# A change to a kernel

A Trainium2 kernel in raw Bass. Each change is traced through the code before it is run; then its result is given, and at the end why.

## The inputs

From the reference program:

~~~python
D_MODEL = 1024
BATCH = 1
SEQ = 128
DEPTH = 1
DEC_BATCH = 1
DEC_SEQ = 512
PAST_LEN = 256
GRID_W = 64
MIX_WIDTH = D_MODEL
ATTN_WIDTH = MIX_WIDTH // 2
N_HEADS = 8
HEAD_DIM = ATTN_WIDTH // N_HEADS
SGU_WIDTH = MIX_WIDTH - ATTN_WIDTH
SGU_GROUPS = 4
SGU_GROUP_DIM = SGU_WIDTH // SGU_GROUPS
CHUNK = 128
WIN_H_MAX = 8
WIN_W = 16
Q_BLOCK = 128
IN_WIDTH = 3 * ATTN_WIDTH + 2 * SGU_WIDTH
N_EXPERTS = 16
N_EXPERT_GROUPS = 4
EXPERTS_PER_GROUP = N_EXPERTS // N_EXPERT_GROUPS
TOP_K = 2
D_EXPERT = 256
EPS = 1e-6
NEG = -1e30
kernel_name = "hybrid_natten_sgu_moe_diffusion_step"
_drawn_inputs = setup_inputs
def setup_inputs(seed: int = 0) -> dict:
    key = jax.random.key(seed)
    ks = jax.random.split(key, 26)
    f32 = jnp.float32
    def nrm(k, shape, scale):
        return jax.random.normal(k, shape, f32) * scale
    D = D_MODEL
    kv_shape = (DEC_BATCH, DEPTH, PAST_LEN, N_HEADS, HEAD_DIM)
    return {
        "x_prompt": nrm(ks[0], (BATCH, SEQ, D), 1.0),
        "x_sample": nrm(ks[1], (DEC_BATCH, DEC_SEQ, D), 1.0),
        "cache_k": nrm(ks[2], kv_shape, 1.0),
        "cache_v": nrm(ks[3], kv_shape, 1.0),
        "c": nrm(ks[4], (DEC_BATCH, D), 1.0),
        "c_ctx": nrm(ks[5], (D,), 1.0),
        "w_ada": nrm(ks[6], (DEPTH, D, 6 * D), 0.5 * D ** -0.5),
        "b_ada": nrm(ks[7], (DEPTH, 6 * D), 0.02),
        "norm1_w": 1.0 + nrm(ks[8], (DEPTH, D), 0.02),
        "norm2_w": 1.0 + nrm(ks[9], (DEPTH, D), 0.02),
        "w_in": nrm(ks[10], (DEPTH, D, IN_WIDTH), D ** -0.5),
        "q_norm_w": 1.0 + nrm(ks[11], (DEPTH, HEAD_DIM), 0.02),
        "k_norm_w": 1.0 + nrm(ks[12], (DEPTH, HEAD_DIM), 0.02),
        "rpb": nrm(ks[13], (DEPTH, N_HEADS, 2 * WIN_H_MAX - 1, 2 * WIN_W - 1), 0.1),
        "w_sgu": nrm(ks[14], (DEPTH, SGU_GROUPS, CHUNK, CHUNK), CHUNK ** -0.5),
        "b_sgu": 1.0 + nrm(ks[15], (DEPTH, SGU_GROUPS, CHUNK), 0.1),
        "sgu_ln_w": 1.0 + nrm(ks[16], (DEPTH, SGU_GROUPS, SGU_GROUP_DIM), 0.02),
        "sgu_ln_b": nrm(ks[17], (DEPTH, SGU_GROUPS, SGU_GROUP_DIM), 0.02),
        "w_out": nrm(ks[18], (DEPTH, MIX_WIDTH, D), MIX_WIDTH ** -0.5),
        "w_router": nrm(ks[19], (D, N_EXPERTS), D ** -0.5),
        "b_router": nrm(ks[20], (N_EXPERTS,), 0.01),
        "w1": nrm(ks[21], (DEPTH, N_EXPERTS, D, D_EXPERT), D ** -0.5),
        "w3": nrm(ks[22], (DEPTH, N_EXPERTS, D, D_EXPERT), D ** -0.5),
        "w2": nrm(ks[23], (DEPTH, N_EXPERTS, D_EXPERT, D), D_EXPERT ** -0.5),
    }
def setup_inputs(seed=0):
    import zlib
    import numpy as np
    out = dict(_drawn_inputs(seed))
    spreads = {}
    factors = {'cache_k': 2.786,
     'norm1_w': 3.099,
     'q_norm_w': 29.331,
     'k_norm_w': 9.838,
     'rpb': 26.789,
     'sgu_ln_w': 22.547,
     'sgu_ln_b': 23.019,
     'norm2_w': 8.0,
     'b_sgu': 4.397,
     'b_router': 5.76}
    for name, (base, spread) in spreads.items():
        noise = np.random.default_rng([zlib.crc32(name.encode()), seed]).standard_normal(out[name].shape)
        drawn = base * np.exp(spread * noise) if base else spread * noise
        out[name] = __import__('jax').numpy.asarray(drawn.astype(out[name].dtype))
    for name, factor in factors.items():
        out[name] = (out[name] * factor).astype(out[name].dtype)
    return out
~~~

## The kernel

This version passes the check below. Parts that the changes do not touch are left out, as marked.

~~~python
from contextlib import ExitStack
import concourse.bass as bass
from concourse import mybir
F32 = mybir.dt.float32
F32R = mybir.dt.float32r
BF16 = mybir.dt.bfloat16
F16 = mybir.dt.float16
U32 = mybir.dt.uint32
I32 = mybir.dt.int32
ALU = mybir.AluOpType
ACT = mybir.ActivationFunctionType
X = mybir.AxisListType.X
P = 128
D = 1024
KD = D // P
GRID_W, GRID_H = 64, 8
HEADS, HD = 8, 64
AW = HEADS * HD
GROUPS = 4
TILES = 5
TOK = TILES * P
CTX, LAT = 0, 1
COLS = P // GRID_H
CACHE = 256
WIN_W, HALF_W = 16, 8
RPB_W = 2 * WIN_W - 1
RPB_H = 2 * GRID_H - 1
RPB_PAD = 16
RUN = (GRID_H - 1) * RPB_W + 3 * COLS
EXPERTS, EG, EPG = 16, 4, 4
DE = 256
MAX_BLOCKS = EXPERTS + 10
SHARED = EXPERTS // 2 - 1
POOL_TILES = 3
NEG = -1e30
EPS = 1e-6
CHUNK = KD * 512
RING = 4
COND = 32
LAT_DVE = 5
INNER, LEFT_EDGE, RIGHT_EDGE = 0, 3, 5
def build(nc, t_in, t_out):
# ... lines 43 to 46 left out
    with ctx:
        def sb(name, shape, dt=F32):
            return ctx.enter_context(nc.sbuf_tensor(name, shape, dt))
        def sb_both(name, n):
            with nc.sbuf_tensor(name, [P, n], F32) as plain:
                pass
            return plain, sb(name + "_r", [P, n], F32R)
        def sem(name):
            return ctx.enter_context(nc.semaphore(name))
        ada_rows = nc.dram_tensor("ada_rows", (6, 2, D), F32, kind="Internal").ap()
        h2_rows = nc.dram_tensor("h2_rows", (TOK, D), F32, kind="Internal").ap()
        slot_out = nc.dram_tensor("slot_out", (MAX_BLOCKS * P, D), F32, kind="Internal").ap()
# ... lines 59 to 77 left out
        att_lo = vvr_r[:, :].rearrange("p (k n) -> p k n", k=4)
# ... lines 79 to 92 left out
        cv = cc[:, 4 * CACHE:].rearrange("p (t n) -> p t n", t=2)
        g1b = cc[:, :].rearrange("p (c n) -> p c n", c=2)
        xt, xt_r = sb_both("xt", 2 * D)
        w2_raw, w2_lo = (cc, xt), (cc_r, xt_r)
        junk = xt[:, 0:D]
        probs = [xt[:, s * 640:(s + 1) * 640] for s in range(2)]
        win = [xt[:, 1280 + s * 384:1280 + (s + 1) * 384] for s in range(2)]
        po, po_r = sb_both("po", 2 * D)
        pT = [po[:, s * 640:(s + 1) * 640].rearrange("p (j n) -> p j n", j=5) for s in range(2)]
        o_row = po[:, 1280:1280 + AW]
        hgT_hi, hgT_lo = [[a.rearrange("p (k n) -> p k n", k=KD) for a in ab] for ab in (
            (po_r[:, 0:D], hu_r[:, 6 * D:7 * D]), (po_r[:, D:2 * D], big_r[:, 5 * CHUNK:5 * CHUNK + D]))]
        h2T = po[:, 0:D].rearrange("p (k n) -> p k n", k=KD)
        rs, rs_r = sb_both("rs", 4 * 512)
        raw = [rs[:, s * 512:(s + 1) * 512] for s in range(2)]
        sq = [rs[:, (2 + s) * 512:(3 + s) * 512] for s in range(2)]
        y_sb = rs[:, 0:D]
        hidT_hi, hidT_lo = [rs_r[:, D + i * DE:D + (i + 1) * DE].rearrange("p (k n) -> p k n", k=2) for i in range(2)]
        wr_sb = sb("wr_sb", [P, KD, EXPERTS])
        ada_s = sb("ada_s", [P, D])
        masks = {m: ada_s[:, i * P:(i + 1) * P] for i, m in enumerate(("left", "right", "from", "upto", "both"))}
        x1_part = [xt[:, D + s * 512:D + (s + 1) * 512] for s in range(2)]
        def sg_hi(j, t):
            if j < 3:
                return rs_r[:, j * TOK + t * P:j * TOK + (t + 1) * P]
            return rs_r[:, 3 * TOK:3 * TOK + P] if t == 0 else hu_r[:, 56 * P + (t - 1) * P:56 * P + t * P]
# ... lines 119 to 124 left out
        ident = sb("ident", [P, P])
        ones = sb("ones", [P, P])
        before = sb("before", [P, P], BF16)
# ... lines 128 to 130 left out
        at = [0]
        def cut(n, shape=None, dt=F32):
            a = small[:, at[0]:at[0] + n]
            at[0] += n
            a = a if dt == F32 else a.bitcast(dt)
            return a if shape is None else a.rearrange(shape[0], **shape[1])
# ... lines 137 to 156 left out
        both = cut((TILES + 1) * EXPERTS // 2).bitcast(BF16)
        idx1 = [cut(1, None, U32) for _ in range(2)]
        r_at = [0]
        def rcut(n):
            a = norms[:, r_at[0]:r_at[0] + n]
            r_at[0] += n
            return a
        banks = [ctx.enter_context(nc.psum_tensor(f"bank{i}", [P, 512], F32)) for i in range(8)]
# ... lines 165 to 170 left out
        fold_ready, ada1_done, bias_zeroed, rows_ready = [sem(n) for n in (
            "fold_ready", "ada1_done", "bias_zeroed", "rows_ready")]
# ... lines 173 to 180 left out
        sg_hi_ready, sg_lo_ready, aT_lo_ready = [sem(n) for n in ("sg_hi_ready", "sg_lo_ready", "aT_lo_ready")]
# ... lines 182 to 185 left out
        bm_ready, scored, win_ready, nmax_ready, exp_done, pT_done, pT_dve, pT_act = [sem(n) for n in (
            "bm_ready", "scored", "win_ready", "nmax_ready", "exp_done", "pT_done", "pT_dve", "pT_act")]
        pv_done, o_ready, aT_done, aT_copied = [sem(n) for n in ("pv_done", "o_ready", "aT_done", "aT_copied")]
# ... lines 189 to 215 left out
        def user_before(key, slot):
            for other, s, hi in reversed(chunks[:[c[0] for c in chunks].index(key)]):
                if slot in (s, hi):
                    return other
            return None
# ... lines 221 to 223 left out
        def tile_rows(prompt, sample, t):
            return prompt if t == 0 else sample[(t - 1) * P:t * P]
# ... lines 226 to 233 left out
            n0 = min(n for n, p in enumerate(proj) if p[0] == in_order[i - 1])
            for piece, t in enumerate((1, 2, 3, 3)):
                split_at.setdefault(n0 + t, []).append((i, piece))
        def positions(ap, t):
            if t == 0:
                return ap[..., 0:P]
            return ap[..., P + t - 1:TOK:4]
        steps = [(t, h) for t in range(TILES) for h in range(HEADS)]
        ada_first = (2, 20)
        ada_at = {first + k: (g, k) for g, first in enumerate(ada_first) for k in range(KD)}
        ada_ends = {first + KD - 1: g for g, first in enumerate(ada_first)}
        def span(t):
            i = t - 1
            lo, hi = max(i - 1, 0), min(i + 1, 3)
            return lo, hi - lo + 1, (LEFT_EDGE if i == 0 else RIGHT_EDGE if i == 3 else INNER)
        def key_tiles(t):
            return 1 if t == 0 else span(t)[1] + 2
        def used(key):
            kind, j = key
            if kind == "ada":
                return (ada1_done, j + 1) if j < 4 else (ada_done, j // 4)
            if kind == "in":
                return proj_done, max(n for n, p in enumerate(proj) if p[0] == j) + 1
            return wout_done, TILES * (j + 1)
        TE = TILES * EXPERTS
# ... lines 259 to 281 left out
        def _(sp):
            def store_rows(g):
                sp.wait_ge(rows_ready, g + 1)
                for q in range(4):
                    v, half = 2 + 2 * g + q // 2, q % 2
                    sp.dma_start(ada_rows[v, :, half * 512:(half + 1) * 512],
                                 ada_s[32 * q:32 * q + 2, g * 512:(g + 1) * 512]).then_inc(row_out, 16)
            for t in range(TILES):
                sp.dma_start(x_sb[:, t, :], tile_rows(x_prompt, x_sample, t)).then_inc(x_in[t], 16)
            for key, slot, _ in chunks:
                kind, j = key
                if (kind, j) == ("ada", 4):
                    sp.wait_ge(zero_ready, 1)
                    fill = slot_out[EXPERTS * P:].rearrange("(p b) (v n) -> p (b v) n", p=P, n=256)
                    sp.dma_start(fill, zero[:].unsqueeze(1).to_broadcast((P, fill.shape[1], 256))).then_inc(
                        slots_zeroed, 16)
                last = user_before(key, slot)
# ... lines 299 to 305 left out
            def load13(b, v, e=None):
                if not (isinstance(b, int) and b == 0):
                    sp.wait_ge(w13_lo_ready, 2 * b - 1 + v)
                src = (w1, w3)[v]
                src = src[b].rearrange("(p k) f -> p (k f)", k=KD) if e is None else src[bass.ds(e, 1)].rearrange(
                    "e (p k) f -> p (e k f)", k=KD)
                sp.dma_start(w13_raw[v], src).then_inc(w13_in[v], 16)
            def load2(b, p, e=None):
                if not (isinstance(b, int) and b < 2):
                    sp.wait_ge(y_done, b - 1)
                src = w2[b].rearrange("(p k) n -> p (k n)", k=2) if e is None else w2[bass.ds(e, 1)].rearrange(
                    "e (p k) n -> p (e k n)", k=2)
                sp.dma_start(w2_raw[p][:, :], src).then_inc(w2_in[p], 16)
# ... lines 319 to 353 left out
        def _(pool):
            steps_done = [0]
            def link(ins):
                steps_done[0] += 1
                ins.then_inc(pool_step, 1)
                pool.wait_ge(pool_step, steps_done[0])
            nc.gpsimd.memset(zero[:], 0.0).then_inc(zero_ready, 1)
            nc.gpsimd.memset(ones[:], 1.0).then_inc(ones_ready, 1)
            nc.gpsimd.memset(ones_b[:], 1.0).then_inc(ones_ready, 1)
            nc.gpsimd.memset(both, 0.0).then_inc(ones_ready, 1)
# ... lines 364 to 392 left out
            def mask(name, rel, side, src):
                first = GRID_H * COLS * rel
                link(nc.gpsimd.affine_select(
                    out=masks[name], in_=src, pattern=[[side * GRID_H, COLS], [0, GRID_H]],
                    compare_op=ALU.is_ge, fill=NEG,
                    base=(first + GRID_H * HALF_W + GRID_H - 1) if side > 0 else GRID_H * (HALF_W - 1) - first,
                    channel_multiplier=-side))
# ... lines 400 to 435 left out
            pool.wait_ge(scored, len(steps))
            pool.wait_ge(pv_done, len(steps))
            for cnd in range(2):
                pool.dma_start(g1b[:, cnd, :], ada_rows[2, cnd].partition_broadcast(P)).then_inc(g1_in, 16)
            for t in range(TILES):
                pool.dma_start(x_sb[:, t, :], tile_rows(x_prompt, x_sample, t)).then_inc(x_again, 16)
            pool.wait_ge(win_ready, len(steps) - HEADS)
            for cnd in range(2):
                for v in range(3):
                    pool.dma_start(bc[:, v, cnd, :], ada_rows[3 + v, cnd].partition_broadcast(P)).then_inc(bc_in, 16)
            for out, step, base, per_row in ((desc, -1, EXPERTS, 0), (iota_b, 1, 0, 0), (iota_p, 1, 0, 0),
                                             (first_slot, P, 0, 0), (next_blk, -P, P * (EXPERTS - 1), 0),
                                             (tokid, P, 0, 1)):
                nc.gpsimd.iota(out, pattern=[[step, out.shape[1]]], base=base, channel_multiplier=per_row,
                               allow_small_or_imprecise_dtypes=True).then_inc(bm_ready, 1)
            for t in range(TILES):
                pool.wait_ge(ms2_ready, t + 1)
                nc.gpsimd.tensor_tensor(xr[:, t:t + 1], xms[:, t:t + 1], mhalf[:, 0:1], ALU.pow).then_inc(n_rstd2, 1)
            pool.wait_ge(hot_b_ready, 1)
            nc.gpsimd.tensor_tensor(hot_bt.rearrange("p (t b) -> p t b", t=TILES),
                                    hot_b.rearrange("p (t b) -> p t b", t=TILES),
                                    tokid.unsqueeze(2).to_broadcast((P, TILES, 56)), ALU.mult).then_inc(hot_b_ready, 1)
            pool.wait_ge(h2_out[0], 16 * 3)
            pool.wait_ge(h2_out[1], 16 * 2)
            pool.wait_ge(table_ready, 1)
            more = pool.value_load(ebi[0:1, 27:28], min_val=SHARED, max_val=MAX_BLOCKS // 2 - 1)
            def hold(i):
                nc.gpsimd.tensor_tensor(held[:, i:i + 1], mhalf[:, 0:1], mhalf[:, 0:1], ALU.mult)
            def gather(b, p):
                nc.gpsimd.tensor_copy(idx1[p], gidx[:, bass.ds(b, 1)]).then_inc(idx_ready, 1)
                pool.wait_ge(idx_ready, b + 1)
                hold(p)
                nc.gpsimd.indirect_dma_start(out=hg[p], out_offset=None, in_=h2_rows,
                                             in_offset=bass.IndirectOffsetOnAxis(ap=idx1[p], axis=0)
                                             ).then_inc(hg_in[p], 16)
# ... lines 471 to 488 left out
        def _(act):
# ... lines 490 to 497 left out
            def copy_xT(t):
                act.wait_ge(xT_done, t + 1)
                nc.scalar.activation(hT[:, 0:4, t * P:(t + 1) * P], banks[2 * (t % 3)][:].rearrange(
                    "p (k n) -> p k n", n=P), ACT.Copy).then_inc(xT_act, 1)
            for t in range(TILES):
                act.wait_ge(x_in[t], 16)
# ... lines 504 to 508 left out
            def split_hi(key, piece, ready):
                if piece == 0:
                    act.wait_ge(ring_in[slot_of[key]], 16 * nth_of[key])
                    last = user_before(key, hi_slot[key])
                    if last:
                        act.wait_ge(*used(last))
                ks = slice(2 * piece, 2 * piece + 2)
                nc.scalar.activation(ring_r[hi_slot[key]][:, ks, :], ring[slot_of[key]][:, ks, :],
                                     ACT.Copy).then_inc(ready, 1)
            for piece in range(4):
                split_hi(("in", 0), piece, win_hi)
# ... lines 520 to 525 left out
            for n, (_, kind, t) in enumerate(proj):
# ... lines 527 to 535 left out
                if kind in ("q", "k"):
                    nc.scalar.activation(sq[i % 2], out[:], ACT.Square).then_inc(raw_ready, 1)
                    nc.scalar.activation(raw[i % 2], out[:], ACT.Copy).then_inc(proj_out, 1)
                elif kind == "v":
                    nc.scalar.activation(v_sb[:, t, :], out[:], ACT.Copy).then_inc(proj_out, 1)
                elif kind == "gv":
                    nc.scalar.activation(raw[i % 2], out[:], ACT.Gelu_apprx_tanh).then_inc(proj_out, 1)
# ... lines 543 to 554 left out
            def softmax(n):
                t, h = steps[n]
                bank = 2 * (n % 2)
                nk = key_tiles(t)
                act.wait_ge(nmax_ready, n + 1)
                if n >= 2:
                    act.wait_ge(pT_done, n - 1)
                if h == 0 and t >= 2:
                    act.wait_ge(o_ready, t - 1)
                w = 0
                if t:
                    w = span(t)[1] * P
                    nc.scalar.activation(probs[n % 2][:, 0:w], win[n % 2][:, 0:w], ACT.Exp, bias=nmax[:, n % 2:n % 2 + 1],
                                         accum_out=sums[:, t % 2, h, 0:1]).then_inc(act_step, 1)
                    src = banks[bank + 1][:, 0:CACHE]
                else:
                    src = banks[bank + 1][:, 0:P]
                nc.scalar.activation(probs[n % 2][:, w:nk * P], src, ACT.Exp, bias=nmax[:, n % 2:n % 2 + 1],
                                     accum_out=sums[:, t % 2, h, 1:2]).then_inc(exp_done, 1)
            def copy_pT(n):
                t, h = steps[n]
                k4 = min(key_tiles(t), 3)
                act.wait_ge(pT_done, n + 1)
                if n >= 2:
                    act.wait_ge(pv_done, n - 1)
                nc.scalar.activation(pT[n % 2][:, 0:k4, :], banks[4][:, 0:k4 * P].rearrange("p (j n) -> p j n", n=P),
                                     ACT.Copy).then_inc(pT_act, 1)
            def copy_aT(t):
                act.wait_ge(aT_done, t + 1)
                nc.scalar.activation(cat_r[:, 0:4, t * P:(t + 1) * P],
                                     banks[4][:].rearrange("p (j n) -> p j n", n=P), ACT.Copy).then_inc(aT_copied, 1)
            def round_sg(j):
                if j == 0:
                    act.wait_ge(sgu_out, TILES)
                row = catT[:, 4 + j, :]
                if j < 3:
                    nc.scalar.activation(rs_r[:, j * TOK:(j + 1) * TOK], row, ACT.Copy).then_inc(sg_hi_ready, 1)
                else:
                    nc.scalar.activation(sg_hi(j, 0), row[:, 0:P], ACT.Copy)
                    nc.scalar.activation(hu_r[:, 56 * P:60 * P], row[:, P:], ACT.Copy).then_inc(sg_hi_ready, 1)
            for n in range(len(steps) + 2):
                if n < len(steps):
                    softmax(n)
                if 1 <= n <= len(steps):
                    copy_pT(n - 1)
                if n in (2, 3, 4, 5):
                    round_sg(n - 2)
                if 36 <= n < 40:
                    split_hi(("out", 0), n - 36, wout_hi)
                if n >= 2 and steps[n - 2][1] == HEADS - 1:
                    copy_aT(steps[n - 2][0])
            for piece in range(4):
                split_hi(("out", 1), piece, wout_hi)
            nc.scalar.activation(warm[:, 0:1], mhalf[:, 0:1], ACT.Sigmoid)
            for t in range(TILES):
                act.wait_ge(x1_ready, TILES + t + 1)
                nc.scalar.activation(junk, x_sb[:, t, :], ACT.Square, accum_out=xss[:, t:t + 1]).then_inc(ss2_ready, 1)
                act.wait_ge(ss2_ready, t + 1)
                act.wait_ge(h2T_done, t + 1)
                if t:
                    act.wait_ge(z_done, t)
                nc.scalar.activation(h2T[:, 0:4, :], banks[4][:].rearrange("p (j n) -> p j n", n=P),
                                     ACT.Copy).then_inc(h2T_act, 1)
            act.wait_ge(z_done, TILES)
            nc.scalar.activation(scores_s, banks[6][:, 0:TILES * EXPERTS], ACT.Sigmoid).then_inc(s_ready, 1)
            nc.scalar.activation(warm[:, 1:2], mhalf[:, 0:1], ACT.Silu)
            def w13_rounded(b, v, p):
                act.wait_ge(w13_in[v], 16 * b + 16)
                if not (isinstance(b, int) and b < 2):
                    act.wait_ge(w13_done, b - 1)
                nc.scalar.activation(w13_hi[p][:, v, :], w13_raw[v], ACT.Copy).then_inc(w13_hi_ready, 1)
            def w2_rounded(b, p, nth):
                act.wait_ge(w2_in[p], 16 * nth)
                if not (isinstance(b, int) and b < 2):
                    act.wait_ge(y_done, b - 1)
                nc.scalar.activation(w2_hi[p], w2_raw[p][:, :], ACT.Copy).then_inc(w2_hi_ready, 1)
            def hgT_rounded(b, p):
                act.wait_ge(hgT_done, b + 1)
                if not (isinstance(b, int) and b < 2):
                    act.wait_ge(w13_done, b - 1)
                for half in range(2):
                    nc.scalar.activation(hgT_hi[p][:, 4 * half:4 * half + 4, :], banks[4 + half][:].rearrange(
                        "p (j n) -> p j n", n=P), ACT.Copy).then_inc(hgT_hi_ready, 1)
            def hidT_rounded(b):
                act.wait_ge(hidT_done, b + 1)
                if not (isinstance(b, int) and b == 0):
                    act.wait_ge(y_done, b)
                nc.scalar.activation(hidT_hi, banks[3][:, 0:2 * P].rearrange("p (j n) -> p j n", n=P),
                                     ACT.Copy).then_inc(hidT_hi_ready, 1)
            def silu(b):
                act.wait_ge(w13_done, b + 1)
                if not (isinstance(b, int) and b == 0):
                    act.wait_ge(hid_ready, b)
                nc.scalar.activation(sil, banks[6][:, 0:DE], ACT.Silu).then_inc(silu_done, 1)
            def store(b, p):
                act.wait_ge(y_done, b + 1)
                if not (isinstance(b, int) and b == 0):
                    act.wait_ge(y_stored, 16 * b + 16)
                for n in range(2):
                    nc.scalar.activation(y_sb[:, n * 512:(n + 1) * 512], y_banks[p][n][:], ACT.Copy).then_inc(y_act, 1)
                act.wait_ge(y_act, 2 * b + 4)
                rows_ = slot_out[b * P:(b + 1) * P] if isinstance(b, int) else slot_out[bass.ds(b * P, P)]
                act.dma_start(rows_, y_sb).then_inc(y_stored, 16)
            def act_block(b, p, nth):
                w13_rounded(b + 2, 0, p)
                hgT_rounded(b + 2, p)
                w13_rounded(b + 2, 1, p)
                hidT_rounded(b)
                if not (isinstance(b, int) and b == 0):
                    store(b - 1, 1 - p)
                silu(b + 1)
                w2_rounded(b + 1, 1 - p, nth)
# ... lines 667 to 693 left out
            for t in range(TILES):
                act.wait_ge(back_in[t], 32)
                nc.scalar.activation(y_fin[t], y_in[t][0], ACT.Copy, scale=gates[:, 0, t:t + 1]).then_inc(fin_first, 1)
            act.wait_ge(new_out, 32)
        @block.vector
        def _(dve):
            done = [0]
            def link(ins):
                done[0] += 1
                ins.then_inc(dve_step, 1)
                dve.wait_ge(dve_step, done[0])
            V = nc.vector
            def copy_xT(t):
                dve.wait_ge(xT_done, t + 1)
                V.tensor_copy(hT[:, 4:8, t * P:(t + 1) * P], banks[2 * (t % 3) + 1][:].rearrange(
                    "p (k n) -> p k n", n=P)).then_inc(xT_dve, 1)
# ... lines 710 to 721 left out
            def split_lo(key, piece, made, ready):
                dve.wait_ge(*made)
                ks = slice(2 * piece, 2 * piece + 2)
                slot = slot_of[key]
                V.tensor_tensor(ring_r[slot][:, ks, :], ring[slot][:, ks, :],
                                ring_r[hi_slot[key]][:, ks, :].bitcast(F32), ALU.subtract).then_inc(ready, 1)
# ... lines 728 to 730 left out
            for v in range(2):
# ... lines 732 to 741 left out
                else:
                    link(V.tensor_tensor(colA, col, b, ALU.add))
                    link(V.tensor_scalar(colA, colA, 1.0, None, ALU.add))
                    V.tensor_tensor(colA, colA, n1w.unsqueeze(2).to_broadcast((P, KD, 2)), ALU.mult).then_inc(cols_ready, 1)
            dve.wait_ge(cols_ready, 2)
            dve.wait_ge(xT_act, TILES)
# ... lines 748 to 800 left out
            def copy_nT(i):
                _, kind, t = proj[rows[i]]
                dve.wait_ge(nT_done, i + 1)
                V.tensor_copy((qT if kind == "q" else kT)[:, :, t * P:(t + 1) * P],
                              banks[4 + i % 2][:].rearrange("p (j n) -> p j n", n=P)).then_inc(nT_copied, 1)
            def split_next(n):
                for i, piece in split_at.get(n, ()):
                    split_lo(("in", in_order[i]), piece, (win_hi, 4 * i + piece + 1), win_lo)
# ... lines 809 to 817 left out
            for t in range(TILES):
# ... lines 819 to 822 left out
                V.tensor_tensor(positions(catT[:, 4:8, :], t), s, positions(uT, t), ALU.mult).then_inc(sgu_out, 1)
            def rest_sg(j):
                dve.wait_ge(sg_hi_ready, j + 1)
                if j < 3:
                    V.tensor_tensor(cat_r[:, 4 + j, :], catT[:, 4 + j, :], rs_r[:, j * TOK:(j + 1) * TOK].bitcast(F32),
                                    ALU.subtract).then_inc(sg_lo_ready, 1)
                else:
                    V.tensor_tensor(cat_r[:, 7, 0:P], catT[:, 7, 0:P], sg_hi(3, 0).bitcast(F32),
                                    ALU.subtract).then_inc(sg_lo_ready, 1)
                    V.tensor_tensor(cat_r[:, 7, P:], catT[:, 7, P:], hu_r[:, 56 * P:60 * P].bitcast(F32),
                                    ALU.subtract).then_inc(sg_lo_ready, 1)
            def rest_aT(t):
                if t == 0:
                    dve.wait_ge(bias_ready, 14)
                dve.wait_ge(aT_copied, t + 1)
                ts = slice(t * P, (t + 1) * P)
                V.tensor_tensor(att_lo[:, :, ts], banks[4][:].rearrange("p (j n) -> p j n", n=P),
                                cat_r[:, 0:4, ts].bitcast(F32), ALU.subtract).then_inc(aT_lo_ready, 1)
            def ada_group(g):
                dve.wait_ge(row_in, 16 * 8)
                dve.wait_ge(bias_ready, 14)
                dve.wait_ge(ada_done, g + 1)
                out = ada_s[:, g * 512:(g + 1) * 512]
                if g == 0:
                    V.tensor_tensor(out, banks[7][:], bias_q[g], ALU.add).then_inc(rows_ready, 1)
                    return
                dve.wait_ge(n2_in, 32)
                link(V.tensor_tensor(out, banks[7][:], bias_q[g], ALU.add))
                V.scalar_tensor_tensor(out[0:64], out[0:64], 1.0, n2_q[0:64], ALU.add,
                                       ALU.mult).then_inc(rows_ready, 1)
            def largest(n):
                t, h = steps[n]
                bank = 2 * (n % 2)
                p = n % 2
                dve.wait_ge(scored, n + 1)
                if t == 0:
                    link(V.tensor_reduce(m_ctx[:, p:p + 1], banks[bank + 1][:, 0:P], X, ALU.max))
                    V.tensor_scalar(nmax[:, p:p + 1], m_ctx[:, p:p + 1], -1.0, None, ALU.mult).then_inc(nmax_ready, 1)
                    return
                _, nt, piece = span(t)
                dve.wait_ge(bias_ready, {1: 4, 4: 14}.get(t, 10))
                V.tensor_tensor_reduce(out=win[p][:, 0:nt * P], in0=banks[bank][:, 0:nt * P],
                                       in1=bm[:, h, piece:piece + nt, :].rearrange("p v n -> p (v n)"),
                                       scale=1.0, scalar=-3e38, op0=ALU.add, op1=ALU.max,
                                       accum_out=m_win[:, p:p + 1]).then_inc(win_ready, 1)
                link(V.tensor_reduce(m_ctx[:, p:p + 1], banks[bank + 1][:, 0:CACHE], X, ALU.max))
                dve.wait_ge(win_ready, n - HEADS + 1)
                V.tensor_scalar(nmax[:, p:p + 1], m_ctx[:, p:p + 1], m_win[:, p:p + 1], -1.0, ALU.max,
                                ALU.mult).then_inc(nmax_ready, 1)
            def copy_pT(n):
                t, h = steps[n]
                nk = key_tiles(t)
                dve.wait_ge(pT_done, n + 1)
                if nk > 3:
                    if n >= 2:
                        dve.wait_ge(pv_done, n - 1)
                    V.tensor_copy(pT[n % 2][:, 3:nk, :], banks[5][:, 0:(nk - 3) * P].rearrange(
                        "p (j n) -> p j n", n=P)).then_inc(pT_dve, 1)
            def normalise(t):
                dve.wait_ge(exp_done, HEADS * (t + 1))
                if t:
                    dve.wait_ge(act_step, HEADS * t)
                    link(V.tensor_tensor(rsum, sums[:, t % 2, :, 0], sums[:, t % 2, :, 1], ALU.add))
                    link(V.reciprocal(rsum, rsum))
                else:
                    link(V.reciprocal(rsum, sums[:, 0, :, 1]))
                dve.wait_ge(pv_done, HEADS * (t + 1))
                if t:
                    dve.wait_ge(aT_done, t)
                V.tensor_tensor(o_row.rearrange("p (h d) -> p h d", h=HEADS),
                                banks[6][:].rearrange("p (h d) -> p h d", h=HEADS),
                                rsum.unsqueeze(2).to_broadcast((P, HEADS, HD)), ALU.mult).then_inc(o_ready, 1)
            for n in range(len(steps) + 2):
                if n < len(steps):
                    largest(n)
                if 1 <= n <= len(steps):
                    copy_pT(n - 1)
                if n - 1 in ada_ends:
                    ada_group(ada_ends[n - 1])
                if n >= 2 and steps[n - 2][1] == HEADS - 1:
                    normalise(steps[n - 2][0])
                    rest_aT(steps[n - 2][0])
                if n in (3, 4, 5, 6):
                    rest_sg(n - 3)
                if 37 <= n < 41:
                    split_lo(("out", 0), n - 37, (wout_hi, n - 36), wout_lo)
            for piece in range(4):
                split_lo(("out", 1), piece, (wout_hi, 5 + piece), wout_lo)
            dve.wait_ge(g1_in, 32)
            dve.wait_ge(new_out, 32)
            def second_norm(t):
                cnd = LAT if t else CTX
                dve.wait_ge(ss2_ready, t + 1)
                V.tensor_scalar(xms[:, t:t + 1], xss[:, t:t + 1], 1.0 / D, EPS, ALU.mult, ALU.add).then_inc(ms2_ready, 1)
                dve.wait_ge(n_rstd2, t + 1)
                if t >= 2:
# ... lines 919 to 940 left out
            def b3(a, n, w):
                return a.rearrange("p (t e) -> p t e", t=n)
            def wide(a, n, w):
                return a.unsqueeze(2).to_broadcast((P, n, w))
# ... lines 945 to 954 left out
            def first_largest(hot, val, n, t1, best, order):
                v3, h3, o3 = b3(val, TILES, n), b3(hot, TILES, n), b3(t1, TILES, n)
                link(V.tensor_reduce(best, v3, X, ALU.max))
                link(V.tensor_tensor(o3, v3, wide(best, TILES, n), ALU.is_ge))
                link(V.tensor_tensor(o3, o3, order.unsqueeze(1).to_broadcast((P, TILES, n)), ALU.mult))
                link(V.tensor_reduce(best, o3, X, ALU.max))
                link(V.tensor_tensor(h3, o3, wide(best, TILES, n), ALU.is_equal))
# ... lines 962 to 990 left out
            V.tensor_tensor(hot_b.rearrange("p (s b) -> p s b", s=10), wide(blk_u, 10, 28),
                            iota_b.unsqueeze(1).to_broadcast((P, 10, 28)), ALU.is_equal).then_inc(hot_b_ready, 1)
            link(V.tensor_scalar(place_u, slot_u, P - 1, None, ALU.bitwise_and))
            for half in range(2):
                ss = slice(5 * half, 5 * half + 5)
                V.tensor_tensor(hot_s.rearrange("p (s n) -> p s n", s=10)[:, ss], wide(place_u[:, ss], 5, P),
                                iota_p.unsqueeze(1).to_broadcast((P, 5, P)), ALU.is_equal).then_inc(hot_ready, 1)
            link(V.tensor_tensor(cmp_e.rearrange("p (b e) -> p b e", e=EXPERTS), wide(iota_b[:, 0:12], 12, EXPERTS),
                                 bend.unsqueeze(1).to_broadcast((P, 12, EXPERTS)), ALU.is_ge))
# ... lines 1000 to 1017 left out
            def w13_rest(b, v, p):
                dve.wait_ge(w13_hi_ready, 2 * b + v + 1)
                V.tensor_tensor(w13_lo[p][:, v, :], w13_raw[v], w13_hi[p][:, v, :].bitcast(F32),
                                ALU.subtract).then_inc(w13_lo_ready, 1)
            def w2_rest(b, p):
                dve.wait_ge(w2_hi_ready, b + 1)
                V.tensor_tensor(w2_lo[p][:, :], w2_raw[p][:, :], w2_hi[p].bitcast(F32),
                                ALU.subtract).then_inc(w2_lo_ready, 1)
            def hgT_rest(b, p):
                for half in range(2):
                    dve.wait_ge(hgT_hi_ready, 2 * b + half + 1)
                    ks = slice(4 * half, 4 * half + 4)
                    V.tensor_tensor(hgT_lo[p][:, ks, :], banks[4 + half][:].rearrange("p (j n) -> p j n", n=P),
                                    hgT_hi[p][:, ks, :].bitcast(F32), ALU.subtract).then_inc(hgT_lo_ready, 1)
            def hidT_rest(b):
                dve.wait_ge(hidT_hi_ready, b + 1)
                V.tensor_tensor(hidT_lo, banks[3][:, 0:2 * P].rearrange("p (j n) -> p j n", n=P),
                                hidT_hi.bitcast(F32), ALU.subtract).then_inc(hidT_lo_ready, 1)
            def hidden(b, p):
                dve.wait_ge(silu_done, b + 1)
                V.tensor_tensor(hid[p], banks[6][:, DE:2 * DE], sil, ALU.mult).then_inc(hid_ready, 1)
            def dve_block(b, p):
                w2_rest(b, p)
                w13_rest(b + 2, 0, p)
                hgT_rest(b + 2, p)
                hidT_rest(b)
                w13_rest(b + 2, 1, p)
                hidden(b + 1, 1 - p)
# ... lines 1046 to 1071 left out
                    dve.wait_ge(fin_moe, t + 1)
                    V.tensor_tensor(f, f, x_sb[:, t, :], ALU.add).then_inc(fin_last, 1)
        @block.tensor
        def _(pe):
            T = nc.tensor
            def arrived(key):
                slot = slot_of[key]
                pe.wait_ge(ring_in[slot], 16 * nth_of[key])
                return ring[slot]
            def three(out, lhs, rhs, start, stop):
                T.matmul(out, lhs[0], rhs[0], start=start, stop=False)
                T.matmul(out, lhs[0], rhs[1], start=False, stop=False)
                return T.matmul(out, lhs[1], rhs[0], start=False, stop=stop)
            def ada(j):
                w = arrived(("ada", j))
                if j >= 2:
                    pe.wait_ge(ada_copied, j - 1)
                for k in range(KD):
                    q = k % 4
                    ins = T.matmul(banks[6 + j % 2][32 * q:32 * (q + 1), :], silT[:, k, :], w[:, k, :],
                                   start=(k < 4), stop=(k >= 4))
                ins.then_inc(ada1_done, 1)
# ... lines 1094 to 1117 left out
            def norm_T(i):
                pe.wait_ge(raw_normed, i + 1)
                if i >= 2:
                    pe.wait_ge(nT_copied, i - 1)
                for j in range(4):
                    ins = T.transpose(banks[4 + i % 2][:, j * P:(j + 1) * P], raw[i % 2][:, j * P:(j + 1) * P], ident[:])
                ins.then_inc(nT_done, 1)
# ... lines 1125 to 1152 left out
            pe.wait_ge(norms_in, 96)
            pe.wait_ge(nT_copied, 2 * TILES)
            for t in range(TILES):
                if t >= 2:
                    pe.wait_ge(sgu_out, t - 1)
                for g in range(GROUPS):
                    ins = T.matmul(banks[4 + t % 2][:, g * P:(g + 1) * P], vv[:, t, g * P:(g + 1) * P],
                                   wsT[:, g * P:(g + 1) * P], start=True, stop=True)
                ins.then_inc(sgu_done, 1)
            def ada_part(g, k):
                if k == 0 and g:
                    pe.wait_ge(rows_ready, g)
                for q in range(4):
                    w = arrived(("ada", 4 + 4 * g + q))
                    ins = T.matmul(banks[7][32 * q:32 * (q + 1), :], silT[:, k, :], w[:, k, :], start=(k == 0),
                                   stop=(k == KD - 1))
                if k == KD - 1:
                    ins.then_inc(ada_done, 1)
            def scores(n):
                t, h = steps[n]
                hp, lo = h // 2, HD * (h % 2)
                bank = 2 * (n % 2)
                if n >= 2:
                    pe.wait_ge(exp_done, n - 1)
                q = qT[lo:lo + HD, hp, t * P:(t + 1) * P]
                if t == 0:
                    T.matmul(banks[bank + 1][:, 0:P], q, kT[lo:lo + HD, hp, 0:P], start=True,
                             stop=True).then_inc(scored, 1)
                    return
                first, nt, _ = span(t)
                T.matmul(banks[bank][:, 0:nt * P], q, kT[lo:lo + HD, hp, (1 + first) * P:(1 + first + nt) * P],
                         start=True, stop=True)
                T.matmul(banks[bank + 1][:, 0:CACHE], q, ckT[lo:lo + HD, hp, :], start=True,
                         stop=True).then_inc(scored, 1)
            def prob_T(n):
                t, h = steps[n]
                pe.wait_ge(exp_done, n + 1)
                if t:
                    pe.wait_ge(act_step, n - HEADS + 1)
                if n >= 1:
                    pe.wait_ge(pT_act, n)
                    if dve_copies(n - 1):
                        pe.wait_ge(pT_dve, dve_copies(n - 1))
                if n >= 2 and steps[n - 2][1] == HEADS - 1:
                    att_T(steps[n - 2][0])
                    pe.wait_ge(aT_lo_ready, steps[n - 2][0] + 1)
                for j in range(key_tiles(t)):
                    bank, at_ = (4, j) if j < 3 else (5, j - 3)
                    ins = T.transpose(banks[bank][:, at_ * P:(at_ + 1) * P], probs[n % 2][:, j * P:(j + 1) * P], ident[:])
                ins.then_inc(pT_done, 1)
            def dve_copies(n):
                return sum(key_tiles(steps[m][0]) > 3 for m in range(n + 1))
            def values(n):
                t, h = steps[n]
                pe.wait_ge(pT_act, n + 1)
                if dve_copies(n):
                    pe.wait_ge(pT_dve, dve_copies(n))
                if h == 0 and t:
                    pe.wait_ge(o_ready, t)
                lo = h * HD
                nk = key_tiles(t)
                for j in range(nk):
                    if t == 0:
                        v = v_sb[:, 0, lo:lo + HD]
                    elif j < nk - 2:
                        v = v_sb[:, 1 + span(t)[0] + j, lo:lo + HD]
                    else:
                        v = cv[:, j - (nk - 2), lo:lo + HD]
                    ins = T.matmul(banks[6][:, lo:lo + HD], pT[n % 2][:, j, :], v, start=(j == 0),
                                   stop=(j == nk - 1))
                ins.then_inc(pv_done, 1)
            def att_T(t):
                pe.wait_ge(o_ready, t + 1)
                for j in range(4):
                    ins = T.transpose(banks[4][:, j * P:(j + 1) * P], o_row[:, j * P:(j + 1) * P], ident[:])
                ins.then_inc(aT_done, 1)
            pe.wait_ge(cache_in, 64)
            pe.wait_ge(sgu_out, TILES)
            scores(0)
            for n in range(len(steps)):
                if n + 1 < len(steps):
                    scores(n + 1)
                if n in ada_at:
                    ada_part(*ada_at[n])
                prob_T(n)
                if n:
                    values(n - 1)
            values(len(steps) - 1)
            att_T(TILES - 1)
            pe.wait_ge(exp_done, len(steps))
            pe.wait_ge(aT_lo_ready, TILES)
            pe.wait_ge(sg_lo_ready, GROUPS + 1)
            def router(t):
                pe.wait_ge(h2_ready, t + 1)
                if t:
                    pe.wait_ge(h2T_act, t)
                    pe.wait_ge(h2T_dve, t)
                hrow = h2[t % 2].rearrange("p (c k) -> p k c", k=KD)
                for k in range(KD):
# ... lines 1252 to 1291 left out
            def token_T(b, p, nth):
                pe.wait_ge(hg_in[p], 16 * nth)
                if not (isinstance(b, int) and b == 0):
                    pe.wait_ge(hgT_lo_ready, 2 * b)
                hrow = hg[p].rearrange("p (c k) -> p k c", k=KD)
                for k in range(KD):
                    ins = T.transpose(banks[4 + k // 4][:, (k % 4) * P:(k % 4 + 1) * P], hrow[:, k, :], ident[:])
                ins.then_inc(hgT_done, 1)
# ... lines 1300 to 1312 left out
            def hidden_T(b, p):
                pe.wait_ge(hid_ready, b + 1)
                if not (isinstance(b, int) and b == 0):
                    pe.wait_ge(hidT_lo_ready, b)
                hrow = hid[p].rearrange("p (c k) -> p k c", k=2)
                for k in range(2):
                    ins = T.transpose(banks[3][:, k * P:(k + 1) * P], hrow[:, k, :], ident[:])
                ins.then_inc(hidT_done, 1)
            def down(b, p):
                pe.wait_ge(hidT_lo_ready, b + 1)
                pe.wait_ge(w2_lo_ready, b + 1)
                if not (isinstance(b, int) and b < 2):
                    pe.wait_ge(y_act, 2 * b)
                for n in range(2):
                    for k in range(2):
                        fs = slice(k * D + n * 512, k * D + (n + 1) * 512)
                        ins = three(y_banks[p][n][:], (hidT_hi[:, k, :], hidT_lo[:, k, :]),
                                    (w2_hi[p][:, fs], w2_lo[p][:, fs]), k == 0, k == 1)
                ins.then_inc(y_done, 1)
            def pe_block(b, p, nth):
                token_T(b + 2, p, nth)
                up(b + 1, 1 - p, 0)
                hidden_T(b, p)
                up(b + 1, 1 - p, 1)
                down(b, p)
# ... lines 1338 to 1353 left out
_INS = ("x_prompt", "x_sample", "cache_kt", "cache_v", "c", "c_ctx", "w_ada", "b_ada", "norm1_w", "norm2_w", "w_in",
        "q_norm_w", "k_norm_w", "rpb_runs", "w_sgu_t", "b_sgu", "ln_w", "ln_b", "w_out", "w_router", "b_router", "w1",
        "w3", "w2")
_OUTS = (("y_prompt", (P, D)), ("y_sample", (4 * P, D)), ("new_k", (P, AW)), ("new_v", (P, AW)))
def kernel(x_prompt, x_sample, cache_k, cache_v, c, c_ctx, w_ada, b_ada, norm1_w, norm2_w, w_in, q_norm_w, k_norm_w,
# ... lines 1359 to 1361 left out
    from concourse.bass_utils import run_bass_kernel_spmd
    def a(x, *shape):
        return np.ascontiguousarray(np.asarray(x).reshape(shape))
    rpb_flat = np.zeros(2 * RPB_PAD + np.asarray(rpb).size, np.asarray(rpb).dtype)
# ... lines 1366 to 1385 left out
    ins = [nc.dram_tensor(n, arrays[n].shape, mybir.dt.from_np(arrays[n].dtype), kind="ExternalInput").ap()
           for n in _INS]
    outs = [nc.dram_tensor(n, shape, F32, kind="ExternalOutput").ap() for n, shape in _OUTS]
# ... lines 1389 to 1391 left out
    def in_order(x):
        return np.ascontiguousarray(x.reshape(GRID_W, 2, -1).transpose(1, 0, 2))
# ... lines 1394 to 1396 left out
~~~

## The check

Each version is built for the chip and then run in the instruction-level simulator with its race detector on. The run must end, and the outputs must be finite and agree with the reference within bounds. A version can fail by a data race, a semaphore race, a deadlock, NaN or inf, wrong values, a read of memory that it has not written, or a refusal by the build. The simulator fills memory that was never written with NaN and refuses most reads of bytes that still belong to an earlier tile.

## Change 1, to the kernel above

~~~diff
--- before.py
+++ after.py
@@ -99,13 +99,14 @@
         win = [xt[:, 1280 + s * 384:1280 + (s + 1) * 384] for s in range(2)]
         po, po_r = sb_both("po", 2 * D)
         pT = [po[:, s * 640:(s + 1) * 640].rearrange("p (j n) -> p j n", j=5) for s in range(2)]
-        o_row = po[:, 1280:1280 + AW]
+        o_rows = [po[:, 1280:1280 + AW]] * TILES
         hgT_hi, hgT_lo = [[a.rearrange("p (k n) -> p k n", k=KD) for a in ab] for ab in (
             (po_r[:, 0:D], hu_r[:, 6 * D:7 * D]), (po_r[:, D:2 * D], big_r[:, 5 * CHUNK:5 * CHUNK + D]))]
         h2T = po[:, 0:D].rearrange("p (k n) -> p k n", k=KD)
         rs, rs_r = sb_both("rs", 4 * 512)
         raw = [rs[:, s * 512:(s + 1) * 512] for s in range(2)]
         sq = [rs[:, (2 + s) * 512:(3 + s) * 512] for s in range(2)]
+        o_rows[0] = rs[:, 0:AW]
         y_sb = rs[:, 0:D]
         hidT_hi, hidT_lo = [rs_r[:, D + i * DE:D + (i + 1) * DE].rearrange("p (k n) -> p k n", k=2) for i in range(2)]
         wr_sb = sb("wr_sb", [P, KD, EXPERTS])
@@ -240,6 +241,8 @@
             return ap[..., P + t - 1:TOK:4]
         steps = [(t, h) for t in range(TILES) for h in range(HEADS)]
         ada_first = (2, 20)
+        turn_at = {14: 0, 18: 1, 30: 2, 34: 3}
+        busy_at = {0: 0, 1: 0, 16: 1, 32: 3}
         ada_at = {first + k: (g, k) for g, first in enumerate(ada_first) for k in range(KD)}
         ada_ends = {first + KD - 1: g for g, first in enumerate(ada_first)}
         def span(t):
@@ -582,10 +585,11 @@
             def copy_aT(t):
                 act.wait_ge(aT_done, t + 1)
                 nc.scalar.activation(cat_r[:, 0:4, t * P:(t + 1) * P],
-                                     banks[4][:].rearrange("p (j n) -> p j n", n=P), ACT.Copy).then_inc(aT_copied, 1)
+                                     banks[7][:].rearrange("p (j n) -> p j n", n=P), ACT.Copy).then_inc(aT_copied, 1)
             def round_sg(j):
                 if j == 0:
                     act.wait_ge(sgu_out, TILES)
+                    act.wait_ge(aT_done, 1)
                 row = catT[:, 4 + j, :]
                 if j < 3:
                     nc.scalar.activation(rs_r[:, j * TOK:(j + 1) * TOK], row, ACT.Copy).then_inc(sg_hi_ready, 1)
@@ -597,12 +601,13 @@
                     softmax(n)
                 if 1 <= n <= len(steps):
                     copy_pT(n - 1)
-                if n in (2, 3, 4, 5):
-                    round_sg(n - 2)
+                if n in (16, 17, 18, 19):
+                    round_sg(n - 16)
                 if 36 <= n < 40:
                     split_hi(("out", 0), n - 36, wout_hi)
-                if n >= 2 and steps[n - 2][1] == HEADS - 1:
-                    copy_aT(steps[n - 2][0])
+                if n in turn_at:
+                    copy_aT(turn_at[n])
+            copy_aT(TILES - 1)
             for piece in range(4):
                 split_hi(("out", 1), piece, wout_hi)
             nc.scalar.activation(warm[:, 0:1], mhalf[:, 0:1], ACT.Sigmoid)
@@ -836,7 +841,7 @@
                     dve.wait_ge(bias_ready, 14)
                 dve.wait_ge(aT_copied, t + 1)
                 ts = slice(t * P, (t + 1) * P)
-                V.tensor_tensor(att_lo[:, :, ts], banks[4][:].rearrange("p (j n) -> p j n", n=P),
+                V.tensor_tensor(att_lo[:, :, ts], banks[7][:].rearrange("p (j n) -> p j n", n=P),
                                 cat_r[:, 0:4, ts].bitcast(F32), ALU.subtract).then_inc(aT_lo_ready, 1)
             def ada_group(g):
                 dve.wait_ge(row_in, 16 * 8)
@@ -889,23 +894,25 @@
                 dve.wait_ge(pv_done, HEADS * (t + 1))
                 if t:
                     dve.wait_ge(aT_done, t)
-                V.tensor_tensor(o_row.rearrange("p (h d) -> p h d", h=HEADS),
+                V.tensor_tensor(o_rows[t].rearrange("p (h d) -> p h d", h=HEADS),
                                 banks[6][:].rearrange("p (h d) -> p h d", h=HEADS),
                                 rsum.unsqueeze(2).to_broadcast((P, HEADS, HD)), ALU.mult).then_inc(o_ready, 1)
             for n in range(len(steps) + 2):
                 if n < len(steps):
                     largest(n)
+                if n - 1 in turn_at:
+                    rest_aT(turn_at[n - 1])
                 if 1 <= n <= len(steps):
                     copy_pT(n - 1)
                 if n - 1 in ada_ends:
                     ada_group(ada_ends[n - 1])
                 if n >= 2 and steps[n - 2][1] == HEADS - 1:
                     normalise(steps[n - 2][0])
-                    rest_aT(steps[n - 2][0])
-                if n in (3, 4, 5, 6):
-                    rest_sg(n - 3)
+                if n in (17, 18, 19, 20):
+                    rest_sg(n - 17)
                 if 37 <= n < 41:
                     split_lo(("out", 0), n - 37, (wout_hi, n - 36), wout_lo)
+            rest_aT(TILES - 1)
             for piece in range(4):
                 split_lo(("out", 1), piece, (wout_hi, 5 + piece), wout_lo)
             dve.wait_ge(g1_in, 32)
@@ -1078,6 +1085,8 @@
                 slot = slot_of[key]
                 pe.wait_ge(ring_in[slot], 16 * nth_of[key])
                 return ring[slot]
+            def keep_busy(out):
+                T.matmul(out, ident[:], ones[:].unsqueeze(1).to_broadcast((P, out.shape[1] // P, P)), start=True, stop=True)
             def three(out, lhs, rhs, start, stop):
                 T.matmul(out, lhs[0], rhs[0], start=start, stop=False)
                 T.matmul(out, lhs[0], rhs[1], start=False, stop=False)
@@ -1159,9 +1168,12 @@
                     ins = T.matmul(banks[4 + t % 2][:, g * P:(g + 1) * P], vv[:, t, g * P:(g + 1) * P],
                                    wsT[:, g * P:(g + 1) * P], start=True, stop=True)
                 ins.then_inc(sgu_done, 1)
+                keep_busy(banks[7][:, 0:256] if t < TILES - 1 else banks[7][:])
+            keep_busy(banks[7][:])
             def ada_part(g, k):
                 if k == 0 and g:
                     pe.wait_ge(rows_ready, g)
+                    pe.wait_ge(aT_lo_ready, 2)
                 for q in range(4):
                     w = arrived(("ada", 4 + 4 * g + q))
                     ins = T.matmul(banks[7][32 * q:32 * (q + 1), :], silT[:, k, :], w[:, k, :], start=(k == 0),
@@ -1193,9 +1205,6 @@
                     pe.wait_ge(pT_act, n)
                     if dve_copies(n - 1):
                         pe.wait_ge(pT_dve, dve_copies(n - 1))
-                if n >= 2 and steps[n - 2][1] == HEADS - 1:
-                    att_T(steps[n - 2][0])
-                    pe.wait_ge(aT_lo_ready, steps[n - 2][0] + 1)
                 for j in range(key_tiles(t)):
                     bank, at_ = (4, j) if j < 3 else (5, j - 3)
                     ins = T.transpose(banks[bank][:, at_ * P:(at_ + 1) * P], probs[n % 2][:, j * P:(j + 1) * P], ident[:])
@@ -1223,8 +1232,11 @@
                 ins.then_inc(pv_done, 1)
             def att_T(t):
                 pe.wait_ge(o_ready, t + 1)
+                pe.wait_ge(rows_ready, 1 if t < 2 else 2)
+                if t:
+                    pe.wait_ge(aT_lo_ready, t)
                 for j in range(4):
-                    ins = T.transpose(banks[4][:, j * P:(j + 1) * P], o_row[:, j * P:(j + 1) * P], ident[:])
+                    ins = T.transpose(banks[7][:, j * P:(j + 1) * P], o_rows[t][:, j * P:(j + 1) * P], ident[:])
                 ins.then_inc(aT_done, 1)
             pe.wait_ge(cache_in, 64)
             pe.wait_ge(sgu_out, TILES)
@@ -1234,11 +1246,19 @@
                     scores(n + 1)
                 if n in ada_at:
                     ada_part(*ada_at[n])
+                if n in busy_at:
+                    if busy_at[n]:
+                        pe.wait_ge(aT_lo_ready, busy_at[n])
+                    keep_busy(banks[7][:])
+                if n in turn_at:
+                    att_T(turn_at[n])
                 prob_T(n)
                 if n:
                     values(n - 1)
             values(len(steps) - 1)
             att_T(TILES - 1)
+            for _ in range(4):
+                keep_busy(banks[5][:, 256:512])
             pe.wait_ge(exp_done, len(steps))
             pe.wait_ge(aT_lo_ready, TILES)
             pe.wait_ge(sg_lo_ready, GROUPS + 1)
~~~

### Trace

1. The hunks in order:
 - `o_rows`: entry 0 is `rs[:, 0:AW]`; entries 1 to 4 stay at `po[:, 1280:1792]`.
 - `turn_at` {14:0, 18:1, 30:2, 34:3} and `busy_at` {0:0, 1:0, 16:1, 32:3} are added.
 - ACT: `copy_aT` reads bank 7; `round_sg(0)` also waits `aT_done` 1; the `round_sg` calls move from n 2..5 to 16..19; `copy_aT` follows `turn_at`, with tile 4 after the loop.
 - DVE: `rest_aT` reads bank 7 at n-1 in `turn_at`; `normalise` writes `o_rows[t]`; `rest_sg` moves to n 17..20; `rest_aT(4)` follows the loop.
 - PE: `keep_busy` is new; it writes bank 7 in the sgu loop, after it and at `busy_at`, and `banks[5][:, 256:512]` at the end. `ada_part` waits `aT_lo_ready` 2 when g=1, k=0. `att_T` leaves `prob_T`, writes bank 7, and waits `rows_ready` and `aT_lo_ready`.

2. Does `o_rows[0]` overwrite live bytes? It covers `raw[0]`, columns 0..511 of rs. `normalise(0)` runs at DVE n=9 after `pv_done` 8. PE reaches values only after `nT_copied` 10 and `sgu_out` 5, so its `norm_T` reads are over, and `pv_done` follows `pT_act`, so ACT's projection writes are over too. The passing kernel let ACT write this region from n=2 after `sgu_out` alone; DVE now writes later and behind ACT. Any unprinted reader that ACT waited for is therefore inherited through `pT_act`.

3. Does `round_sg` destroy `o_rows[0]` early? `round_sg(0)` writes `rs_r[0:640]` at ACT n=16 behind `aT_done` 1, incremented by the last transpose of `att_T(0)`. Matmuls complete in program order, so all four reads are over. DVE's write is ordered before it through `o_ready`. This pair is closed.

4. Can `normalise(1)` overwrite an unread row? Its destination is po, different from tile 0's, and it waits `aT_done` 1. Tiles 2, 3 and 4 wait `aT_done` 2, 3, 4 at DVE n=25, 33, 41; the transposes run at PE n=18, 30, 34. pT occupies po 0..1279 and the row starts at 1280, so there is no overlap.

5. First turn, for deadlock. PE n=14: `scores(15)`, then `att_T(0)` waits `o_ready` 1 (DVE n=9), `rows_ready` 1 (DVE n=10, after PE finishes ada group 0 at n=9). Those DVE trips need scores at most to 10. ACT n=14: `softmax(14)` needs `nmax_ready` 15 and `pT_done` 13; `copy_pT(13)` needs `pT_done` 14; all earlier. Then `copy_aT(0)`. DVE n=15: `largest(15)` needs `scored` 16, issued before `att_T(0)`; `rest_aT(0)` needs `aT_copied` 1, then `copy_pT(14)`. No arrow goes back.

6. Second turn. `normalise(1)` at DVE n=17 needs `pv_done` 16, from `values(15)` at PE n=16, and `scored` 18, also from PE n=16. PE n=16's `keep_busy` waits `aT_lo_ready` 1, from DVE n=15. PE n=17's `values(16)` waits `o_ready` 2; DVE n=17 needs only `prob_T(16)` before it. `rest_sg(0)` at DVE n=17 takes `sg_hi_ready` 1 from ACT n=16. PE n=18 transposes tile 1 with `aT_lo_ready` 1; DVE n=19 does `rest_aT(1)`, giving 2. PE n=19 waits `pT_dve` for step 18, behind that `rest_aT(1)`, which needs ACT n=18 and PE n=18 only. `ada_part(1, 0)` at n=20 then finds 2.

7. Third and fourth turns. Ada group 1 ends at PE n=27 and DVE n=28 raises `rows_ready` to 2; `att_T(2)` at n=30 waits 2, `o_ready` 3 (DVE n=25) and `aT_lo_ready` 2. DVE n=31 gives 3, needed at PE n=32. `att_T(3)` at n=34 needs `o_ready` 4, from DVE n=33 after `values(31)` at PE n=32. DVE n=35 gives 4. Last: `normalise(4)` at n=41, `att_T(4)`, ACT's `copy_aT(4)` and DVE's `rest_aT(4)` after their loops, giving 5. The chain terminates.

8. Is bank 7 ever read while PE writes it? Its uses run: busy 0, 1; ada g0 2..9, read by DVE and closed by `rows_ready` 1; att 0; busy 16 (`aT_lo_ready` 1); att 1; ada g1 (2); att 2 (`rows_ready` 2); busy 32 (3); att 3; att 4 (4). ACT's read precedes DVE's by `aT_copied`, so `aT_lo_ready` covers both readers. Every new group starts with `start=True` and completes before another begins, so leftover written bits cannot add.

9. What about `keep_busy` inside the sgu loop? Bank 7 earlier held `ada(3)`; its reader feeds the columns that later projections need. Which banks the projections use is in left-out lines, so no reader overlap can be established there. The printed groups use banks 4 and 5 for sgu, 6 and 7 for ada, which suggests bank 7 is idle.

10. Are the operands of `keep_busy` written and legal? PE already uses `ident` for transposes. `ones` is filled by the first Pool memsets with `ones_ready`; PE's own wait is left out, though ident's construction comes later on Pool. The moving operand is [128, c, 128] with a zero middle step, 256 or 512 elements, fp32; output is at most 2 KiB, one bank. Whether the builder compares its rank with the flat output is not printed; the element counts agree.

11. Removing `att_T` from `prob_T` also removed its `aT_lo_ready` wait. It protected bank 4 from ACT's and DVE's attention reads; both moved to bank 7. The remaining bank 4 reader, `copy_pT`, is covered by `pT_act`.

12. The tail writes bank 5 columns 256..511. The only reader, `copy_pT(39)`, has nk=4 and reads columns 0..127; `values(39)` waited for `pT_dve`. ACT does not read bank 5 there. That write is free of conflict.

13. Delayed sgu splitting: catT rows 4..7 must survive to DVE n=20, and `hu_r[56P:60P]` is written at ACT n=19 instead of 5. The printed Pool reloads come after `pv_done` 40. SP's w13 starts are partly left out, and no printed line writes these bytes between. PE waits `sg_lo_ready` 5 before the output projection: three plus two increments, unchanged.

14. Weighing: nothing printed fails. The riskiest new accesses are the bank 7 turns, closed by `pe.wait_ge(aT_lo_ready, t)` and the `rows_ready` wait, and the early write of rs, closed by `aT_done` 1. The residual risk is the unprinted bank assignment before the attention loop, and the readiness and shape of `ones`. The forecast is a pass.

Verdict before the run: it passes the check (chance of passing: 85 in 100).

### Result

The version passed the check. It also gave the right result on a Trainium2 chip.

## Why change 1 passed

A near version failed with a data race:

~~~text
PsumBankConflict: PSUM bank conflict (core 0): DVE READ(bank5) and the earlier PE WRITE(bank5) both use PSUM bank 5, partitions 0-31, and nothing orders them: the earlier instruction is PE instruction #961 and engine DVE is only synchronized with PE instructions through #954.
Prior Instruction I-3702 :  PE Matmult out=[dt.float32@bank5_set+256:[[512, 128], [1, 256]]] in=[dt.float32@ones_set:[[128, 128], [0, 2], [1, 128]], dt.float32@ident_set:[[128, 128], [1, 128]]] start_tensor_calc=True stop_tensor_calc=True tile_size=(128, 128) tile_position=(0, 0) 
[cut]
~~~

From that version to this one:

~~~diff
--- before.py
+++ after.py
@@ -243,5 +243,5 @@
         ada_first = (2, 20)
         turn_at = {14: 0, 18: 1, 30: 2, 34: 3}
-        busy_at = {0: 2, 1: 2, 15: 1, 16: 2, 19: 1, 24: 2, 31: 1, 32: 2, 35: 1}
+        busy_at = {0: 0, 1: 0, 16: 1, 32: 3}
         ada_at = {first + k: (g, k) for g, first in enumerate(ada_first) for k in range(KD)}
         ada_ends = {first + KD - 1: g for g, first in enumerate(ada_first)}
@@ -1248,6 +1248,7 @@
                     ada_part(*ada_at[n])
                 if n in busy_at:
-                    for _ in range(busy_at[n]):
-                        keep_busy(banks[5][:, 256:512])
+                    if busy_at[n]:
+                        pe.wait_ge(aT_lo_ready, busy_at[n])
+                    keep_busy(banks[7][:])
                 if n in turn_at:
                     att_T(turn_at[n])
~~~

Bank 7 is now shared by `keep_busy`, `ada_part` and `att_T`, and a filler matmul has no consumer to order it. The risky spot is trip 16: ACT's `copy_aT(0)` and DVE's `rest_aT(0)` read the bank, then PE overwrites it. `pe.wait_ge(aT_lo_ready, busy_at[n])` holds PE for value 1 at trip 16 and value 3 at trip 32. DVE raises that count only after `aT_copied`, so one wait covers both readers. The `rows_ready` waits in `att_T` cover the ada reads.

The near version wrote `banks[5][:, 256:512]` instead, with no wait. `copy_pT(n)` on DVE waits for `pT_done` n+1 and, from step 8 on, for `pv_done` n-1, and the filler of trip n+1 comes after both increments. The pair is likely trip 15's filler and `copy_pT(14)`: after `prob_T(14)` come four `values(13)` matmuls, two of `scores(16)` and the filler, seven instructions, as from #954 to #961. Trip 16's first filler and trip 35's have the same gap but come later.

The read takes columns 0..127, the write 256..511. The message applies the rule by bank and partitions. The Trainium skill's PSUM page says the same: disjoint columns of one bank and quadrant still collide. The tail filler on bank 5 remains, after `values(39)` waited for `pT_dve`.

The trace in hindsight. Step 8 decided it, with step 12 for the tail. Step 6 is false in "DVE n=17 needs only `prob_T(16)` before it": `normalise(1)` also needs `pv_done` 16 from `values(15)`, issued after `prob_T(16)` in PE trip 16, and `rest_sg(0)` needs `sg_hi_ready` 1. No cycle follows. Step 12 is false in "The only reader, `copy_pT(39)`": every `copy_pT` of tiles 1 to 4 reads bank 5, tiles 2 and 3 columns 0..255; step 39 is the last of them. Step 8 is inexact in "completes before another begins": `ada_part` keeps four groups open in bank 7 at once, one for each value of `q`; they lie in different quadrants, so none clears another's written bits. Steps 2, 9, 10 and 13 rested partly on left-out lines. The pass settles, for the run made, the legality of the zero-step `ones` operand and the bank 7 use before attention. The trace did not consider fillers on bank 5 inside the loop; the passing version has none.

To carry over. When filler matmuls with unused results are added, check every reader of the whole PSUM bank on other engines and find the wait that orders the filler against it; disjoint columns do not help.
